# A change to a kernel

A Trainium2 kernel in Tile. Each change is traced through the code before it is run; then its result is given, and at the end why.

## The inputs

From the reference program:

~~~python
D_MODEL = 1024
BATCH = 1
SEQ = 1024
DEPTH = 1
DSA_PATTERNS = ((128, 1), (512, 4), (2048, 16))
DSA_GROUPS = 3
DSA_HEADS = 8
DSA_HEAD_DIM = 64
DSA_WIDTH = DSA_HEADS * DSA_HEAD_DIM
DSA_BLOCK = 128
ROPE_THETA = 10000.0
GDN_HEADS = 8
GDN_KEY_DIM = 64
GDN_VAL_DIM = 64
GDN_K_WIDTH = GDN_HEADS * GDN_KEY_DIM
GDN_V_WIDTH = GDN_HEADS * GDN_VAL_DIM
GDN_CONV = 4
GDN_CHUNK = 64
NORM_EPS = 1e-6
IN_SIZES = (
    DSA_GROUPS * 3 * DSA_WIDTH,
    DSA_WIDTH,
    2 * GDN_K_WIDTH + GDN_V_WIDTH,
    GDN_V_WIDTH,
    GDN_HEADS,
    GDN_HEADS,
    D_MODEL,
    D_MODEL,
)
IN_WIDTH = sum(IN_SIZES)
kernel_name = 'hybrid_dilated_attn_gated_deltanet_block'
_drawn_inputs = setup_inputs
def setup_inputs(seed: int = 0) -> dict:
    key = jax.random.key(seed)
    ks = jax.random.split(key, 12)
    f32 = jnp.float32
    x = jax.random.normal(ks[0], (BATCH, SEQ, D_MODEL), f32)
    norm_w = 1.0 + 0.05 * jax.random.normal(ks[1], (DEPTH, D_MODEL), f32)
    w_in = jax.random.normal(ks[2], (DEPTH, D_MODEL, IN_WIDTH), f32) * D_MODEL ** -0.5
    conv_w = jax.random.normal(ks[3], (DEPTH, GDN_CONV, 2 * GDN_K_WIDTH + GDN_V_WIDTH), f32) * GDN_CONV ** -0.5
    a_log = jnp.log(jax.random.uniform(ks[4], (DEPTH, GDN_HEADS), f32, 1.0, 16.0))
    dt_bias = 0.5 * jax.random.normal(ks[5], (DEPTH, GDN_HEADS), f32)
    gdn_norm_w = 1.0 + 0.05 * jax.random.normal(ks[6], (DEPTH, GDN_VAL_DIM), f32)
    w_up_a = jax.random.normal(ks[7], (DEPTH, DSA_WIDTH, D_MODEL), f32) * DSA_WIDTH ** -0.5
    w_up_b = jax.random.normal(ks[8], (DEPTH, GDN_V_WIDTH, D_MODEL), f32) * GDN_V_WIDTH ** -0.5
    w_out = jax.random.normal(ks[9], (DEPTH, D_MODEL, D_MODEL), f32) * D_MODEL ** -0.5
    final_norm_w = 1.0 + 0.05 * jax.random.normal(ks[10], (D_MODEL,), f32)
    return {'x': x, 'norm_w': norm_w, 'w_in': w_in, 'conv_w': conv_w, 'a_log': a_log,
            'dt_bias': dt_bias, 'gdn_norm_w': gdn_norm_w, 'w_up_a': w_up_a, 'w_up_b': w_up_b,
            'w_out': w_out, 'final_norm_w': final_norm_w}
def setup_inputs(seed=0):
    import zlib
    import numpy as np
    out = dict(_drawn_inputs(seed))
    spreads = {}
    factors = {'gdn_norm_w': 3.654}
    for name, (base, spread) in spreads.items():
        noise = np.random.default_rng([zlib.crc32(name.encode()), seed]).standard_normal(out[name].shape)
        drawn = base * np.exp(spread * noise) if base else spread * noise
        out[name] = jnp.asarray(drawn.astype(out[name].dtype))
    for name, factor in factors.items():
        out[name] = (out[name] * factor).astype(out[name].dtype)
    return out
~~~

## The kernel

This version passes the check below. Parts that the changes do not touch are left out, as marked.

~~~python
from contextlib import ExitStack
from itertools import zip_longest
import numpy as np
import concourse.bass as bass
import concourse.tile as tile
from concourse import mybir
from concourse._compat import with_exitstack
F32 = mybir.dt.float32
F16 = mybir.dt.float16
BF16 = mybir.dt.bfloat16
AF = mybir.ActivationFunctionType
ALU = mybir.AluOpType
AX = mybir.AxisListType
PSUM = bass.MemoryType.PSUM
S = 1024
D = 1024
KT = 8
EPS = 1e-6
H_SCALE = 16.0
W_SCALE = 256.0
P_SCALE = 1.0 / (H_SCALE * W_SCALE)
# ... lines 22 to 31 left out
RUNS7 = 28
SEVENS = ([att_unit(g, hs, w) for g in (1, 0) for hs in range(2) for w in range(2)]
          + [U_GATE + i for i in (0, 6, 7)] + [U_Z + i for i in range(4)])
SOLVE_LATER = 1500
SILU = ((1, 2), (0, 0), (1, 0))
ATT_LEAD = 4
ATT_PACE = (2, 2, 1)
ATT_PACE_LAST = (2, 1, 1)
V_LAG = 14
K_LAG = 4
Q_LAG = (10, 4)
PACE = (4, 3)
UW_LAG = (8, 10, 6)
OB_LAG = 12
ZS = 1
SCAN_LEAD = 6
OG = 2
TURN_LAG = 16
SUMS_AT = (4, 36, 68, 100)
MERGE_TICKS = 5
# ... lines 52 to 57 stand in the diff
def hybrid_block(ctx: ExitStack, tc: tile.TileContext, A):
    nc = tc.nc
    V, SC, PE, GP = nc.vector, nc.scalar, nc.tensor, nc.gpsimd
    def STT(out, in0, scalar, in1, op0, op1, eng=None):
        (eng or V).scalar_tensor_tensor(out, in0, scalar, in1, op0=op0, op1=op1)
    def TT(out, in0, in1, op, eng=None):
        (eng or V).tensor_tensor(out, in0, in1, op)
    ctx.enter_context(tc.manual_schedule(engines={nc.tensor.engine}))
    base = ctx.enter_context(tc.tile_pool(name="base", bufs=1))
    ps = ctx.enter_context(tc.tile_pool(name="ps", bufs=1, space=PSUM))
    def bank(tag, bufs):
        return ps.tile([128, 512], F32, name=f"ps_{tag}", tag=tag, bufs=bufs)
    start = [ctx.enter_context(ExitStack()) for _ in range(2)]
    wst = ctx.enter_context(tc.tile_pool(name="wst", bufs=1))
    sp = start[0].enter_context(tc.tile_pool(name="start", bufs=1))
    spr = start[1].enter_context(tc.tile_pool(name="startr", bufs=1, side="right"))
    xt = sp.tile([128, 4, D], F32, name="xt")
    xs = {i: spr.tile([128, KT, 256], F32, name=f"xs{i}") for i in (2, 3)}
    nwr = spr.tile([128, D], F32, name="nwr")
    def load_xt(t, c):
        cs = slice(512 * c, 512 * c + 512)
        nc.sync.dma_start(out=xt[:, t, cs], in_=A["x"][t * 128:t * 128 + 128, cs])
    def load_x(i):
        for c in range(2):
            nc.sync.dma_start(out=xs[i][:, 4 * c:4 * c + 4], in_=A["xT"][i - 2, :, 4 * c:4 * c + 4])
    for c in range(2):
        load_xt(0, c)
    nc.sync.dma_start(out=nwr, in_=A["nwr"])
    cons = base.tile([128, A["cons"].shape[1]], F32, name="cons")
    nc.sync.dma_start(out=cons[:, :128 + KT], in_=A["cons"][:, :128 + KT])
# ... lines 88 to 92 left out
    normw = part(KT)
    later = part(128)
# ... lines 95 to 103 left out
    hide_b = base.tile([128, 64], BF16, name="hide_b")
    ident_b = base.tile([128, 128], BF16, name="ident_b")
    cw = base.tile([128, 12, 4], F32, name="cw")
    epsc = base.tile([128, 1], F32, name="epsc")
    V.memset(epsc, EPS)
    onec = base.tile([128, 1], F32, name="onec")
    V.memset(onec, 1.0)
    h_hi = base.tile([128, KT, S], F16, name="h_hi", tag="h_hi")
    h_lo = base.tile([128, KT, S], F16, name="h_lo", tag="h_lo")
    nw16 = base.tile([128, KT], F32, name="nw16")
    V.tensor_scalar(nw16, normw, H_SCALE, None, op0=ALU.mult)
    first = base.tile([128, 1], F32, name="first")
    SC.activation(first, epsc, AF.Sqrt)
    last_pe = [None]
    order_only = mybir.DependencyInfo(mybir.DependencyClass.NoSync, mybir.DependencyReason.DATA)
    def in_turn(i):
        if last_pe[0]:
            tc.add_manual_dep(i.ins, last_pe[0], order_only, reason="in turn")
    def load_w(src, c, n=256, eng=None):
        st = wst.tile([128, 4, n], F32, name="wstage", tag="wstage", bufs=2)
        (eng or nc.gpsimd).dma_start(out=st, in_=src[:, 4 * c:4 * c + 4])
        return st
    def w_hi(st, hi, c):
        in_turn(SC.activation(hi[:, 4 * c:4 * c + 4], st, AF.Copy, scale=W_SCALE))
    def w_lo(st, hi, lo, c):
        STT(lo[:, 4 * c:4 * c + 4], st, W_SCALE, hi[:, 4 * c:4 * c + 4], ALU.mult, ALU.subtract)
    def w_tile(n):
        return wst.tile([128, KT, 256], F16, name=n, tag=n, bufs=2)
    def unit_tiles():
        return [w_tile(n) for n in ("whi", "wlo")]
    def mm3_steps(out, w, mov, ks=range(KT), first=True, last=True):
        wh, wl = w
        mh, ml = mov
        ks = list(ks)
        for i, k in enumerate(ks):
            PE.matmul(out, lhsT=wh(k), rhs=mh(k), start=first and i == 0, stop=False, skip_group_check=True)
            PE.matmul(out, lhsT=wh(k), rhs=ml(k), start=False, stop=False, skip_group_check=True)
            last_pe[0] = PE.matmul(out, lhsT=wl(k), rhs=mh(k), start=False, stop=last and i == len(ks) - 1,
                                   skip_group_check=True).ins.name
            yield
    def mm3(*a, **kw):
        for _ in mm3_steps(*a, **kw):
            pass
    def proj(w, ct, hf, out):
        hi, lo = w
        p = bank("mm", 3)
        cs, ts = slice(ct * 128, ct * 128 + 128), slice(hf * 512, hf * 512 + 512)
        n = 0
        for _ in mm3_steps(p, (lambda k: hi[:, k, cs], lambda k: lo[:, k, cs]),
                           (lambda k: h_hi[:, k, ts], lambda k: h_lo[:, k, ts])):
            n += 1
            if n == KT:
                out(p)
            yield
    class Feed:
        def __init__(self):
            self.units, self.done, self.cur, self.late, self.now = [], set(), None, [], 0
        def add(self, name, src, gen):
            self.units.append((name, src, gen))
        def later(self, n, fn):
            self.late.append((self.now + n, fn))
        def ahead(self, i, left):
            if i < len(self.units):
# ... lines 167 to 169 left out
                for at, fn in zip(src.AFTER_SEVEN if busy else src.AFTER, steps):
                    if (RUNS7 if busy else RUNS) - left >= at:
                        fn()
        def lates(self):
            self.now += 1
            due = [fn for n, fn in self.late if n <= self.now]
            self.late = [x for x in self.late if x[0] > self.now]
            for fn in due:
                fn()
        def step(self):
            if self.cur is None:
                if len(self.done) == len(self.units):
                    return False
                _, src, gen = self.units[len(self.done)]
# ... lines 184 to 189 left out
            if self.left == 0:
                assert next(self.cur, "end") == "end"
                self.done.add(self.units[len(self.done)][0])
# ... lines 193 to 195 left out
        def tick(self, n, limit=None):
            for _ in range(n):
                if limit in self.done or not self.step():
                    break
        def until(self, name):
            while name not in self.done:
                assert self.step()
        def flush(self):
            while self.late:
                if not self.step():
                    self.lates()
# ... lines 207 to 212 left out
    class Normal:
        SPLITS, RUNS, AFTER, AFTER_SEVEN = 2, RUNS, (0, 8, 14), (1, 18, 21)
        def __init__(self, src):
            self.src, self.blocks, self.st, self.split_done = src, [], None, 0
        def load(self):
            if self.st is None:
                with tc.high_priority():
                    self.st = [load_w(self.src, c) for c in range(2)]
        def split(self, c):
# ... lines 222 to 225 left out
            if c == 0:
                self.blocks.extend(unit_tiles())
            w_hi(self.st[c], self.blocks[0], c)
            w_lo(self.st[c], *self.blocks, c)
    class Seven:
        SPLITS, RUNS, AFTER, AFTER_SEVEN = 4, RUNS7, (0, 20, 27), (1, 14, 20, 26)
        PAIRS = (("11", "11+21"), ("11+21+22", "12"), ("21+22", "22"), ("11+12+21+22",))
        def __init__(self, unit):
            self.src, self.blocks, self.part, self.split_done = A["w7"][SEVENS.index(unit)], [], {}, 0
        def load(self):
            if self.part:
                return
            with tc.high_priority():
                for n in range(2):
                    st = wst.tile([128, 4, 256], F32, name="wstage", tag="wstage", bufs=2)
                    st = st.rearrange("p a b -> p (a b)").rearrange("p (s n) -> p s n", n=512)
                    nc.gpsimd.dma_start(out=st, in_=self.src[:, 2 * n:2 * n + 2])
                    for j in range(2):
                        self.part["11 21 22 12".split()[2 * n + j]] = st[:, j]
        def split(self, n):
# ... lines 246 to 250 left out
            for b, name in enumerate(self.PAIRS[n]):
                if name not in self.part:
# ... lines 253 to 255 left out
                    in_turn(V.tensor_tensor(self.part[name], self.part[x], self.part[y], ALU.add))
                in_turn(SC.activation(t[:, b, 0], self.part[name], AF.Copy, scale=W_SCALE))
                STT(t[:, b, 1], self.part[name], W_SCALE, t[:, b, 0], ALU.mult, ALU.subtract)
                self.blocks.append([t[:, b, x].rearrange("p (k c) -> p k c", c=128) for x in (0, 1)])
    mov7 = {}
    def by_channel(n, w, p, first):
        hi, lo = mov7[n]
        return mm3_steps(p, (lambda k: w[0][:, k], lambda k: w[1][:, k]), (hi, lo), ks=range(4), first=first)
    def by_token(g):
        def product(n, w, p, first):
            for i in range(4):
                def rows(x):
                    if g == 0:
                        return lambda k: x(k)[:, 128 * i:128 * i + 128]
                    return lambda k: x(k).rearrange("p (n r) -> p r n", r=4)[:, i]
                for _ in mm3_steps(p[:, 128 * i:128 * i + 128], [rows(x) for x in mov7[n]],
                                   [lambda k, x=x: x[:, k] for x in w], ks=range(4), first=first and i == 0):
                    pass
                yield
        return product
    def seven_products(blocks, out, product=by_channel):
        x, q = bank("mm", 3), bank("mm", 3)
        def step(n, p, fn, first=False):
            for i, _ in enumerate(product(n, blocks[n], p, first)):
# ... lines 280 to 282 left out
        def copy(dst, src):
            with tc.high_priority():
                SC.copy(dst, src)
        y, rest = [], []
        def seed_y():
            y.append(bank("mm", 3))
            copy(y[0], x)
        def keep():
            rest.append(wst.tile([128, 512], F32, name="x7", tag="x7", bufs=1))
            copy(rest[0], q)
        yield from step(0, x, seed_y, True)
        yield from step(1, q, keep, True)
        yield from step(2, x, lambda: copy(q, x))
# ... lines 296 to 299 left out
    feed = Feed()
    def add_unit(name, unit, gen, gen7):
        if unit in SEVENS:
            feed.add(name, Seven(unit), gen7)
        else:
            feed.add(name, Normal(A["w"][unit]), gen)
    rr = base.tile([128, 8], F32, name="rr")
    diag = base.tile([128, 2, 128], F32, name="diag", tag="diag", bufs=1)
    def add_squares(i, acc, c):
        eng = GP
        for k in (4 * c, 4 * c + 2):
            dst = acc if k == 0 else sp.tile([128, 2, 256], F32, name="sq", tag="sq", bufs=2)
            SC.activation(dst, xs[i][:, k:k + 2], AF.Square)
            if k:
                TT(acc, acc, dst, ALU.add, eng)
        if c:
            TT(acc[:, 0], acc[:, 0], acc[:, 1], ALU.add, eng)
    def new_acc(i):
        return xt[:, i, 0:512].rearrange("p (a b) -> p a b", a=2)
    def rstd(i, acc):
        pr = bank("G", 2)
# ... lines 321 to 324 left out
        SC.activation(r, pr[:, 0:2], AF.Sqrt, bias=epsc, scale=1.0 / D)
        V.reciprocal(r, r)
        TT(diag, ident[:, None, :].to_broadcast([128, 2, 128]), r[:, :, None].to_broadcast([128, 2, 128]), ALU.mult)
    def spread(i):
        pb = bank("G", 2)
        PE.matmul(pb[:, :256], lhsT=ones, rhs=diag.rearrange("p a b -> p (a b)"), start=True, stop=True)
        return pb
    def scale_x(i, pb, c, eng=None):
        for k in range(4 * c, 4 * c + 4):
            x = xs[i][:, k]
            STT(x, x, nw16[:, k:k + 1], pb[:, :256], ALU.mult, ALU.mult, eng)
    def split_h(i, c, n=4):
        for k in range(4 * c, 4 * c + 4, n):
            x, hl = xs[i][:, k:k + n], [h[:, k:k + n, i * 256:i * 256 + 256] for h in (h_hi, h_lo)]
            SC.copy(hl[0], x)
            TT(hl[1], x, hl[0], ALU.subtract)
    def quarter(p, w, ct, i):
        cs, ts = slice(ct * 128, ct * 128 + 128), slice(i * 256, i * 256 + 256)
        mm3(p[:, i % 2 * 256:i % 2 * 256 + 256], (lambda k: w[0][:, k, cs], lambda k: w[1][:, k, cs]),
            (lambda k: h_hi[:, k, ts], lambda k: h_lo[:, k, ts]), first=(i % 2 == 0))
    def rstd_rows(t):
        for c in range(2):
            junk = sp.tile([128, 2, 256], F32, name="sq", tag="sq", bufs=2).rearrange("p a b -> p (a b)")
            SC.activation(junk, xt[:, t, 512 * c:512 * c + 512], AF.Square, accum_out=ss[:, 2 * t + c:2 * t + c + 1])
        s0, s1 = ss[:, 2 * t:2 * t + 1], ss[:, 2 * t + 1:2 * t + 2]
        SC.activation(s0, s0, AF.Identity, bias=epsc, scale=1.0 / D)
        SC.activation(s1, s1, AF.Sqrt, bias=s0, scale=1.0 / D)
        V.reciprocal(s1, s1)
# ... lines 353 to 361 left out
    def split_rows(t, pts, cs=(0, 1)):
        for c in cs:
            p = pts[c].rearrange("p (k n) -> p k n", k=4)
            hi, lo = [h[:, 4 * c:4 * c + 4, t * 128:t * 128 + 128] for h in (h_hi, h_lo)]
            SC.activation(hi, p, AF.Copy, scale=H_SCALE)
            STT(lo, p, H_SCALE, hi, ALU.mult, ALU.subtract)
    def rows_product(ps_, w, t, c):
        ts = slice(t * 128, t * 128 + 128)
# ... lines 370 to 388 left out
    ss = base.tile([128, 8], F32, name="ss0")
# ... lines 390 to 452 left out
        for ct in range(2):
# ... lines 454 to 463 left out
    sums = {n: [sums_p.tile([128, 4, 512], F16, name=f"sum{n}{x}") for x in "hl"] for n in (1, 2, 4, 5)}
# ... lines 465 to 473 left out
    def rope_evict(p, ct, offset=None, rest=None):
        with tc.high_priority(offset=offset):
# ... lines 476 to 481 left out
    def rope_half(g, pt, hf, ab, offset=0):
        d = DIL[g]
        ts = slice(hf * 512, hf * 512 + 512)
        with tc.high_priority(offset=offset):
# ... lines 486 to 561 left out
    def v_unit(g, tiles):
# ... lines 563 to 584 left out
        def gen7(w):
            vs = start()
            def out(c, hf, p, rest):
                cs = slice(128 * c, 128 * c + 128)
# ... lines 589 to 602 left out
    def att_run(g, hs, ts, pace):
# ... lines 604 to 606 left out
        if (g, hs) == sets[-1]:
            room = ap.tile([128, 2048], F32, name="osbs", tag="Ks", bufs=2)
# ... lines 609 to 611 left out
        def blocks(j):
            if g == 2:
                return [j]
            first = j == 0 if g == 0 else j % 2 == 0
            return [j] if first else [j - 1, j]
        def scores(s):
# ... lines 618 to 625 left out
            ks = slice(kb[0] * 128, kb[0] * 128 + 128 * nk)
# ... lines 627 to 641 left out
            for u in range(2):
                hd = 2 * u + par
                SC.activation(P[:, u, :128 * nk], P[:, u, :128 * nk], AF.Exp, bias=osb[:, 256 + hd:257 + hd],
                              scale=-1.0, accum_out=osb[:, 260 + hd:261 + hd])
        def turn(s):
# ... lines 647 to 716 left out
        SC.activation(f, sml, AF.Exp, scale=-1.0)
# ... lines 718 to 742 left out
    sig = {}
    gsp = {}
    gpool = [rp, "ro", 2]
    def gate_unit(i, out):
        br, u = ("a", i) if i < 4 else ("b", i - 4)
# ... lines 748 to 760 left out
    def gate_spill(br, dt, hf, p, rest=None):
        if (br, dt) not in gsp:
            gsp[br, dt] = tc.dram_tile([128, S], F32, name=f"gsp{br}{dt}")
        t = gpool[0].tile([128, 512], F32, name="gst", tag=gpool[1], bufs=gpool[2])
# ... lines 765 to 767 left out
        SC.activation(t, p, AF.Tanh, scale=0.5 * P_SCALE)
# ... lines 769 to 774 left out
    def sums_of_h(k):
        x = {}
        for i in range(2):
            for j in range(2):
                x[i, j] = rp.tile([128, 512], F32, name="hx", tag=f"rt{j + 1}" if i == 0 else "ro", bufs=1 if i == 0 else 2)
                ts = slice(512 * j, 512 * j + 512)
# ... lines 781 to 785 left out
        for n, t in ((4, x[0, 0]), (1, x[0, 1]), (2, x[1, 1]), (5, x[1, 0])):
            hi, lo = [y[:, k] for y in sums[n]]
# ... lines 788 to 814 left out
        left = sum(u.RUNS for _, u, _ in feed.units[len(feed.done):names.index(("v",) + nxt) + 1])
# ... lines 816 to 820 left out
    kp = ctx.enter_context(tc.tile_pool(name="keys", bufs=1))
    kT = [kp.tile([128, 16, 64], F32, name=f"kT{c}", tag="kT", bufs=4) for c in range(4)]
# ... lines 823 to 825 left out
    def conv_unit(hb, what, dst_of, then=None):
        def gen(w):
            for c in range(2):
                cidx = 4 * what + 2 * hb + c
                dst = dst_of(c)
                last = []
# ... lines 832 to 873 left out
    for t in range(8):
        tk = slice(t * 128, t * 128 + 128)
# ... lines 876 to 888 left out
    V.tensor_scalar(beta, beta, 1.0, None, op0=ALU.add)
# ... lines 890 to 892 left out
    SC.activation(tmpa, tmpa, AF.Exp, scale=-1.0)
    SC.activation(tmpa, tmpa, AF.Ln, bias=onec)
# ... lines 895 to 903 left out
    for c2 in range(2):
        V.tensor_scalar(gx[:, :, c2], gg, half_ind[:, c2:c2 + 1], None, op0=ALU.mult)
    def over_chunks():
        pg = bank("G", 2)
# ... lines 908 to 915 left out
        SC.copy(hi4, pg[:, 192:256].rearrange("p (a t h) -> p a t h", a=2, t=8))
        ggf = gg.rearrange("p t h -> p (t h)")
        PE.matmul(pg[:, 0:64], lhsT=upto, rhs=ggf, start=False, stop=True, skip_group_check=True)
        PE.matmul(pg[:, 64:128], lhsT=later, rhs=ggf, start=False, stop=True, skip_group_check=True)
# ... lines 920 to 923 left out
    feed.later(PG_LAG, over_chunks)
    feed.tick(ATT_LEAD)
    feed.run(att_run(*sets[-1], tiles[sets[-1]], ATT_PACE_LAST))
    feed.flush()
# ... lines 928 to 931 left out
    gp = gctx.enter_context(tc.tile_pool(name="gdn", bufs=1, side="right"))
# ... lines 933 to 935 left out
    E, MT = [], []
    for hb in range(2):
        E.append(gp.tile([128, 8, 2, 2, 64], F32, name=f"E{hb}"))
        MT.append(gp.tile([128, 8, 2, 2, 64], F32, name=f"MT{hb}"))
# ... lines 940 to 954 left out
    def rnorm(dst, ssum, post):
        SC.activation(ssum, ssum, AF.Sqrt, bias=epsc)
        V.reciprocal(dst, ssum)
        if post != 1.0:
            V.tensor_scalar(dst, dst, post, None, op0=ALU.mult)
    def heads_h2(x):
        return x.rearrange("p t (q e) -> p t e q", e=2)
    def decay(hb):
        gh = heads_h2(gg[:, :, 4 * hb:4 * hb + 4])
        for t in range(8):
            if hb == 0 and t < 2:
                if t == 0:
                    room = wst.tile([128, 512], F32, name="x7", tag="x7", bufs=1)
                gm = room[:, 256 * t:256 * t + 256].rearrange("p (e q i) -> p e q i", e=2, q=2)
# ... lines 969 to 973 left out
            p = bank("G", 2)
            PE.matmul(p[:, :256], lhsT=later, rhs=gm.rearrange("p a b c -> p (a b c)"), start=True, stop=False)
# ... lines 976 to 982 left out
    def keep_keys(hb, t0, p):
        with tc.high_priority():
            SC.copy(key_rows(hb, t0 // 4)[:, t0 % 4:t0 % 4 + 2], p.rearrange("p (t h c) -> p t h c", t=2, c=64))
    def spill_keys(hb):
        hs = slice(4 * hb, 4 * hb + 4)
        for g in range(2):
            ts = slice(4 * g, 4 * g + 4)
            k = key_rows(hb, g)
            kd = p2_.tile([128, 4, 4, 64], F32, name="kd", tag="T1p", bufs=1)
            TT(kd, k, bc(eGl[:, ts, hs], 64), ALU.mult)
            nc.sync.dma_start(out=kd_d[ts, :, hs].rearrange("t p h c -> p t h c"), in_=kd)
            TT(k, k, bc(bgk[:, ts, hs], 64), ALU.mult)
            nc.sync.dma_start(out=kb_d[hb][:, ts], in_=k)
    def sumsq(hb, src, dst, take=None):
        for t0 in range(0, 8, 2):
            p = bank("S", 2)
# ... lines 999 to 1005 left out
            with tc.high_priority():
                SC.activation(p, p, AF.Square)
                V.tensor_reduce(dst[:, t0:t0 + 2], p.rearrange("p (t h c) -> p t h c", t=2, c=64), AX.X, ALU.add)
            feed.tick(2)
    def pairs(hb, src, dst):
        for t0 in (0, 4):
            ps2 = [bank(n, 2) for n in ("GG", "SS")[t0 // 4]]
            for tt in range(4):
                for c in range(2):
                    for h2, c2 in ((0, 0), (1, 1), (0, 1), (1, 0)):
                        rows = slice(64 * h2, 64 * h2 + 64)
                        ch = 2 * (t0 + tt) + c2
                        o = (tt * 2 + c) * 64
                        PE.matmul(ps2[h2][64 * c2:64 * c2 + 64, o:o + 64], lhsT=kT[2 * hb + c][rows, ch],
                                  rhs=src[2 * hb + c][rows, ch], start=(tt == 0 and c == 0), stop=True,
                                  skip_group_check=True)
            for h2 in range(2):
                fl = lambda x: x[:, t0:t0 + 4, h2].rearrange("p t q i -> p t (q i)")
                with tc.high_priority():
                    TT(fl(dst), ps2[h2].rearrange("p (t m) -> p t m", t=4), fl(E[hb]), ALU.mult)
            feed.tick(PAIR_TICKS)
    def keys_side(hb):
        hsl = slice(4 * hb, 4 * hb + 4)
        sumsq(hb, kT, kss, keep_keys)
# ... lines 1030 to 1033 left out
        packs.append(pack[:, 0].rearrange("p t h -> p (t h)"))
        for i, x in enumerate((brk, rk)):
            V.tensor_copy(pack[:, i].rearrange("p t (e q) -> p t e q", e=2), heads_h2(x[:, :, hsl]))
        pairs(hb, kT, MT[hb])
        spill_keys(hb)
        m_d = tc.dram_tile([4, 32, 32, 32], F32, name=f"m_d{hb}")
        for kb in range(4):
# ... lines 1041 to 1044 left out
        pp = bank("G", 2)
        PE.transpose(pp[0:64, 0:128], pack.rearrange("p a t h -> p (a t h)"), ident)
        packT = p2_.tile([64, 128], F32, name="packT", tag="packT", bufs=1)
        SC.copy(packT, pp[0:64, 0:128])
# ... lines 1049 to 1055 left out
    def solve(hb, m_d, bsc):
# ... lines 1057 to 1063 left out
        for k in range(31):
# ... lines 1065 to 1069 left out
            TT(X[:, :k + 1, k + 1:], X[:, :k + 1, k + 1:], tv, ALU.subtract)
        TT(X, X, bsc[:, 1, None, :].to_broadcast([128, 32, 32]), ALU.mult)
        T1 = p2_.tile([128, 32, 32], F32, name="T1", tag="As", bufs=1)
        V.tensor_scalar(T1, X.rearrange("p j i -> p i j"), -1.0, None, op0=ALU.mult)
# ... lines 1074 to 1079 left out
        for kb in range(4):
# ... lines 1081 to 1087 left out
    def merge(hb, T1p, bsp):
        U = MT[hb]
        flat = U.rearrange("p t e q i -> p (t e q) i")
        def left(g):
            py = bank("S", 2)
# ... lines 1093 to 1100 left out
            for c2 in range(2):
                r = slice(64 * c2 + 32, 64 * c2 + 64)
                with tc.high_priority():
                    TT(Y[r], py[r].rearrange("p (n i) -> p n i", i=32), bc(bsp[r, 16 * g:16 * g + 16], 32), ALU.mult)
            Ys[g] = Y
        def right(g):
            pu, Y = bank("O", 1), Ys[g]
# ... lines 1108 to 1114 left out
            for c2 in range(2):
                r = slice(64 * c2, 64 * c2 + 32)
                with tc.high_priority():
                    SC.copy(flat[r, 16 * g:16 * g + 16, 32:64], pu[r].rearrange("p (n i) -> p n i", i=32))
        Ys = {}
        for _ in left(0):
            pass
        feed.tick(MERGE_TICKS)
        for _ in zip_longest(left(1), right(0)):
            pass
        feed.tick(MERGE_TICKS)
        for _ in right(1):
            pass
    def state_parts(hb):
        def load(g):
            ts = slice(4 * g, 4 * g + 4)
# ... lines 1131 to 1133 left out
            nc.sync.dma_start(out=rv, in_=rv_d[ts, :, 4 * hb:4 * hb + 4].rearrange("t p h v -> p t h v"))
            nc.sync.dma_start(out=kb, in_=kb_d[hb][:, ts])
# ... lines 1136 to 1138 left out
        for g in range(2):
            if g and not hb:
                loads.append(load(g))
                feed.tick(UW_LAG[0])
            rv, kb = loads[g]
            ts = slice(4 * g, 4 * g + 4)
            pu, pw = [[bank(n, 2), bank(n, 2)] for n in "GS"]
            for n in range(8):
                t, q, o = n // 2, n % 2, n * 64
                for x in range(2):
                    for r, e in ((0, 0), (1, 1), (0, 1), (1, 0)):
                        rs = slice(64 * r, 64 * r + 64)
# ... lines 1151 to 1159 left out
            for x, ps2 in enumerate((pu, pw)):
                for r in range(2):
                    c2 = r ^ hb
                    uw = p2_.tile([128, 4, 2, 64], F32, name="uw", tag="rv", bufs=3)
                    with tc.high_priority():
                        SC.copy(uw, ps2[r].rearrange("p (t q i) -> p t q i", q=2, i=64))
                    if x:
                        nc.sync.dma_start(out=w_d[ts, c2, :, 2 * hb:2 * hb + 2].rearrange("t p q i -> p t q i"), in_=uw)
                    else:
                        for b in range(2):
                            nc.sync.dma_start(out=u_d[ts, 64 * r:64 * r + 64, c2, b ^ r].rearrange("t p q i -> p t q i"),
                                              in_=uw[64 * b:64 * b + 64])
            yield
    def values(hb):
        def then(c, vT):
            h0 = 4 * hb + 2 * c
            def turn(t0):
                p = bank("O", 1)
# ... lines 1178 to 1181 left out
                with tc.high_priority():
                    TT(rv, p.rearrange("p (t h v) -> p t h v", t=4, v=64),
                       bc(beta[:, t0:t0 + 4, h0:h0 + 2], 64), ALU.mult)
                nc.sync.dma_start(out=rv_d[t0:t0 + 4, :, h0:h0 + 2].rearrange("t p h v -> p t h v"), in_=rv)
            feed.later(V_LAG, lambda: turn(0))
            feed.later(V_LAG + V_GAP, lambda: turn(4))
        conv_unit(hb, 2, lambda c: p2_.tile([128, 16, 64], F32, name="vT", tag="vT", bufs=2), then)
    for hb in range(2):
        values(hb)
        gate_unit(3 + hb, gate_spill)
    for hb in range(2):
        conv_unit(hb, 0, lambda c, hb=hb: qT[2 * hb + c],
                  lambda c, q, hb=hb: nc.sync.dma_start(out=q_d[2 * hb + c], in_=q))
    gate_unit(5, gate_spill)
    side, solved, packs = [], [], []
    for hb in range(2):
        decay(hb)
        side.append(keys_side(hb))
        with tc.high_priority(offset=-SOLVE_LATER):
            solved.append(solve(hb, *side[hb]))
    feed.until(("gdn", 1, 2))
# ... lines 1203 to 1209 stand in the diff
                with tc.high_priority():
                    take(br, 2 * u + c, hf, p, rest)
            yield from seven_products(w, out)
        feed.add(("z", br, u), Seven(U_Z + 2 * (br == "b") + u), gen)
    def z_silu(out, p, rest):
        if rest is not None:
            STT(out, p, -1.0, rest, ALU.mult, ALU.subtract)
            p = out
        SC.activation(out, p, AF.Silu, scale=P_SCALE)
    def z_now(br, ct, hf, p, rest):
        ts = slice(hf * 512, hf * 512 + 512)
        gate = late[0].tile([128, 512], F32, name="zs", tag="zs", bufs=ZS)
        z_silu(gate, p, rest)
        oa = late[0].tile([128, 512], F32, name="oa", tag="oa", bufs=2)
# ... lines 1224 to 1230 stand in the diff
    def z_keep(br, ct, hf, p, rest):
        if ct not in zs:
            zs[ct] = late[1].tile([128, S], F32, name=f"zb{ct}", tag="oTb", bufs=5)
        z_silu(zs[ct][:, hf * 512:hf * 512 + 512], p, rest)
    for u in range(2):
        z_unit("a", u, z_now)
    for u in range(2):
# ... lines 1238 to 1243 stand in the diff
            for c in range(2):
# ... lines 1245 to 1255 stand in the diff
                        p = bank("S", 2) if bi == 0 else bank("mm", 3)
                        for i, _ in enumerate(mm3_steps(
                                p, (lambda k: wh[:, k, cs], lambda k: wl[:, k, cs]),
                                (lambda k: osp[br, k - 4 * bi][:, 0, ts], lambda k: osp[br, k - 4 * bi][:, 1, ts]),
                                ks=range(4 * bi, 4 * bi + 4))):
                            if i == 3:
                                STT(sig[br, dt][:, ts], sig[br, dt][:, ts], 1.0, p, ALU.add, ALU.mult)
# ... lines 1263 to 1271 stand in the diff
        up_unit(u)
    def spill(hb):
        for t0 in (0, 4):
            nc.sync.dma_start(out=a_d[hb][:, t0:t0 + 4],
                              in_=E[hb][:, t0:t0 + 4].rearrange("p t e q i -> p t (e q i)"))
    def state_side(hb):
        parts = state_parts(hb)
        next(parts)
        merge(hb, solved[hb], packs[hb])
        feed.tick(UW_LAG[1])
        for _ in parts:
            feed.tick(UW_LAG[2])
    state_side(0)
    for hb in range(2):
        feed.until(("gdn", hb, 0))
        feed.tick(Q_LAG[hb])
        pairs(hb, qT, E[hb])
        spill(hb)
        sumsq(hb, qT, rq[:, :, 4 * hb:4 * hb + 4])
        if hb == 0:
            state_side(1)
    feed.until(("gate", 5))
    assert not feed.late
    pctx.close()
    fp = ctx.enter_context(tc.tile_pool(name="fin", bufs=1))
    late.append(fp)
    gpool[:] = fp, "gst", 2
# ... lines 1299 to 1301 left out
    fpb = ctx.enter_context(tc.tile_pool(name="finb", bufs=1))
    late.append(fpb)
# ... lines 1304 to 1306 left out
    def rows(b):
        return slice(64 * b, 64 * b + 64)
    order = [(hb, j) for j in range(4) for hb in range(2)]
    for t in range(8):
# ... lines 1311 to 1329 left out
        for c2 in range(2):
            ch = 2 * t + c2
            ov = ob[:, t, 4 * c2:4 * c2 + 4]
            if ch:
                pwq = [bank("S", 2), bank("S", 2)]
# ... lines 1335 to 1341 left out
                with tc.high_priority():
                    for e in range(2):
                        TT(vn[:, c2, e], un[:, c2, e], hv(pwq[e][:, :128]), ALU.subtract)
# ... lines 1345 to 1352 left out
            pS = [bank("G", 2), bank("G", 2)]
# ... lines 1354 to 1358 left out
            with tc.high_priority():
                for hb in range(2):
                    sv = Sb[:, 2 * hb:2 * hb + 2]
                    TT(sv, sv, hv(pS[hb][:, :128]), ALU.add)
            feed.tick(PACE[1])
        po = bank("G", 2)
        for c2 in range(2):
            for n, (hb, j) in enumerate(order):
# ... lines 1367 to 1370 left out
        TT(obt, obt, hv(po), ALU.add)
        sq = cp.tile([128, 8, 64], F32, name="sq", tag="sq", bufs=1)
        SC.activation(sq, obt, AF.Square)
        V.tensor_reduce(oss[:, t], sq, AX.X, ALU.add)
# ... lines 1375 to 1377 left out
    STT(fac, fac, 1.0 / 64.0, oss, ALU.mult, ALU.mult)
    SC.activation(fac, fac, AF.Sqrt, bias=epsc)
    V.reciprocal(fac, fac)
# ... lines 1381 to 1384 left out
    for ct in range(4):
        for hf in range(2):
            ts = slice(hf * 512, hf * 512 + 512)
            ps2 = [bank("G", 2), bank("S", 2)]
            hb, h0 = ct // 2, ct % 2 * 2
            for t in range(4):
                for b in range(2):
                    c2 = b ^ hb
                    PE.transpose(ps2[b][:, 64 * t:64 * t + 64],
                                 ob[rows(b), 4 * hf + t, 4 * c2 + h0:4 * c2 + h0 + 2].rearrange("p h v -> p (h v)"),
                                 ident[rows(b), rows(b)])
            zv = zs[ct][:, ts].rearrange("p (t c i) -> p t c i", c=2, i=64)
            for b in range(2):
                zc = zv[:, :, b ^ hb]
                STT(zc, ps2[b][:, :256].rearrange("p (t i) -> p t i", i=64), gnw, zc, ALU.mult, ALU.mult)
            if ("b", ct) not in osp:
                osp["b", ct] = fpb.tile([128, 2, S], F16, name=f"osb{ct}", tag="oTb", bufs=5)
            n = osp["b", ct]
            sc = H_SCALE
            SC.activation(n[:, 0, ts], zs[ct][:, ts], AF.Copy, scale=sc)
            STT(n[:, 1, ts], zs[ct][:, ts], sc, n[:, 0, ts], ALU.mult, ALU.subtract)
            feed.tick(2)
    feed.until(("gate", 6))
    feed.tick(1)
    cctx.close()
# ... lines 1410 to 1463 stand in the diff
    same = (p[:, None] // 64) == (p[None, :] // 64)
    i64 = np.arange(64)
    cols = [
        same & (p[:, None] > p[None, :]),
        same & (p[:, None] <= p[None, :]),
        np.ones((128, 128)),
        (p[:, None] // 64) == np.arange(2)[None, :],
        (p[:, None] % 64) <= i64[None, :],
        np.where(i64[None, :] < (p[:, None] % 64), -30000.0, 0.0),
    ]
    cons = np.concatenate([np.asarray(c, f) for c in cols], axis=1)
    inv = (f(10000.0) ** (-np.arange(0, 64, 2, dtype=f) / f(64))).astype(f)
    ang = (np.arange(S, dtype=f)[:, None] * inv[None, :]).astype(f).astype(np.float64)
    sc = H_SCALE * P_SCALE
    tabs = np.stack([np.tile(np.cos(ang).T, (4, 1)), np.tile(np.sin(ang).T, (4, 1))], axis=1) * sc
    q = p[:, None]
    k = p[None, :]
    prev = np.where(k >= q, 0.0, NEG)
    diag = np.where(k <= q, 0.0, NEG)
    blk = np.where((k <= q) & ((q - k) % 2 == 0), 0.0, NEG)
    amask = np.concatenate([prev, diag, blk], axis=1)
    return cons, np.ascontiguousarray(tabs.astype(f)), np.ascontiguousarray(amask.astype(f))
def _columns():
    units = []
    for g in range(3):
        for hs in range(2):
            for what in range(3):
                b = g * 1536 + what * 512
                heads = [b + h * 64 for h in range(4 * hs, 4 * hs + 4)]
                if what < 2:
                    units.append([h + d for h in heads for d in range(32)] + [h + d for h in heads for d in range(32, 64)])
                else:
                    units.append(list(range(b + hs * 256, b + hs * 256 + 256)))
    for hb in range(2):
        for what in range(3):
            b = 5120 + what * 512 + hb * 256
            units.append(list(range(b, b + 256)))
# ... lines 1501 to 1503 left out
def _seven(w):
    blk = {f"{i + 1}{j + 1}": w[:, 4 * j:4 * j + 4, 128 * i:128 * i + 128].reshape(128, 512)
           for i in range(2) for j in range(2)}
    order = "11 21 22 12".split()
    return np.stack([blk[n] for n in order], axis=1)
def _layout(x, norm_w, w_in, conv_w, a_log, dt_bias, gdn_norm_w, w_up_a, w_up_b, w_out, final_norm_w):
    c = np.ascontiguousarray
    x, w_in = np.asarray(x)[0], np.asarray(w_in)[0]
    cons, tabs, amask = _constants()
    rows = lambda v: np.broadcast_to(np.asarray(v).reshape(1, -1), (128, np.asarray(v).size))
    cons = np.concatenate([
        np.eye(128, dtype=np.float32),
        np.asarray(norm_w)[0].reshape(KT, 128).T,
        cons,
        np.asarray(conv_w)[0].reshape(4, 12, 128).transpose(2, 1, 0).reshape(128, 48),
        rows(np.asarray(a_log)[0]),
        rows(np.asarray(dt_bias)[0]),
        np.tile(np.asarray(gdn_norm_w)[0], 2).reshape(128, 1),
    ], axis=1)
    wk = w_in.reshape(KT, 128, -1)
    w = np.stack([wk[:, :, cols].transpose(1, 0, 2) for cols in _columns()])
    up = np.concatenate([np.asarray(w_up_a)[0], np.asarray(w_up_b)[0]], axis=0)
    unit = lambda m: m.reshape(KT, 128, 4, 256).transpose(2, 1, 0, 3)
    return {
        "xT": c(x.T.reshape(KT, 128, 4, 256).transpose(2, 1, 0, 3)[2:]),
        "x": c(x),
        "cons": c(cons),
        "nwr": c(rows(norm_w)),
        "tabs": tabs,
        "amask": amask,
        "w": c(w),
# ... lines 1535 to 1541 stand in the diff
    import concourse.bacc as _bacc
    from concourse.bass_utils import run_bass_kernel_spmd as _run
    arrays = _layout(**inputs)
    nc = _bacc.Bacc("TRN2", target_bir_lowering=False, num_devices=1)
    aps = {n: nc.dram_tensor(f"in_{n}", a.shape, mybir.dt.from_np(a.dtype), kind="ExternalInput").ap()
           for n, a in arrays.items()}
    aps["out"] = nc.dram_tensor("out_0", (S, D), F32, kind="ExternalOutput").ap()
    with tile.TileContext(nc) as tc:
        hybrid_block(tc, aps)
    r = _run(nc, [{f"in_{n}": a for n, a in arrays.items()}], core_ids=[0])
    return r.results[0]["out_0"].reshape(1, S, D)
~~~

## The check

Each version is built for the chip and then run in the instruction-level simulator with its race detector on. The run must end, and the outputs must be finite and agree with the reference within bounds. A version can fail by a data race, a semaphore race, a deadlock, NaN or inf, wrong values, a read of memory that it has not written, or a refusal by the build. The simulator fills memory that was never written with NaN and refuses most reads of bytes that still belong to an earlier tile. Tile gives a tile its slot at its first write; tiles of one tag take their slots in the order in which the code first writes them, while other ready work may be reordered; a deadlock over slots is found when the kernel is built.

## Change 1, to the kernel above

~~~diff
--- before.py
+++ after.py
@@ -52,6 +52,7 @@
 V_GAP = 8
 GM_LAG = 2
 PG_LAG = 20
+WO_LAG = 18
 PAIR_TICKS = 4
 M_LAG = 12
 @with_exitstack
@@ -1203,7 +1204,7 @@
     feed.tick(M_LAG)
     osp = {}
     zs = {}
-    late, m16, wo16 = [], [], []
+    late = []
     def z_unit(br, u, take):
         def gen(w):
             def out(c, hf, p, rest):
@@ -1224,7 +1225,7 @@
         nc.sync.dma_start(out=oa, in_=oa_d[ct, :, ts])
         STT(gate, gate, H_SCALE, oa, ALU.mult, ALU.mult)
         if (br, ct) not in osp:
-            osp[br, ct] = late[1].tile([128, 2, S], F16, name=f"os{br}{ct}")
+            osp[br, ct] = late[1].tile([128, 2, S], F16, name=f"os{br}{ct}", tag=f"os{br}{ct}", bufs=1)
         n = osp[br, ct]
         SC.copy(n[:, 0, ts], gate)
         TT(n[:, 1, ts], gate, n[:, 0, ts], ALU.subtract)
@@ -1238,6 +1239,50 @@
         z_unit("b", u, z_keep)
     for i in (6, 7):
         gate_unit(i, gate_spill)
+    M_SCALE = 0.5 * P_SCALE * H_SCALE
+    m7, wo7 = [], {}
+    def split_wo(kk, sts):
+        b11, b12, b21, b22 = [st[:, j] for st in sts for j in range(2)]
+        def put(n, x):
+            hi, lo = [y[:, kk] for y in wo7[n]]
+            in_turn(SC.activation(hi, x, AF.Copy, scale=W_SCALE))
+            STT(lo, x, W_SCALE, hi, ALU.mult, ALU.subtract)
+        put(0, b11)
+        in_turn(V.tensor_tensor(b11, b11, b12, ALU.subtract))
+        put(4, b11)
+        TT(b12, b22, b12, ALU.subtract)
+        put(1, b12)
+        put(6, b22)
+        STT(b22, b22, -1.0, b11, ALU.mult, ALU.subtract)
+        put(2, b22)
+        put(3, b21)
+        STT(b21, b22, -1.0, b21, ALU.mult, ALU.subtract)
+        put(5, b21)
+    def m_parts(k, hf):
+        def tiles_of_pair(dt):
+            return sig["a", dt][:, hf * 512:hf * 512 + 512].rearrange("p (a b i) -> p a b i", a=2, b=2)
+        kk = k % 4
+        x = tiles_of_pair(kk)
+        x0, x1 = x[:, :, 0], x[:, :, 1]
+        def put(n, y):
+            hi, lo = [m7[hf][n][:, l, kk].rearrange("p (a i) -> p a i", a=2) for l in range(2)]
+            SC.activation(hi, y, AF.Copy, scale=M_SCALE)
+            STT(lo, y, M_SCALE, hi, ALU.mult, ALU.subtract)
+        if k < 4:
+            put(0, x0)
+            TT(x0, x0, x1, ALU.add)
+            put(1, x0)
+            return
+        y = tiles_of_pair(k)
+        y0, y1 = y[:, :, 0], y[:, :, 1]
+        TT(x0, x0, y1, ALU.add)
+        put(2, x0)
+        put(3, y0)
+        TT(x1, x1, y1, ALU.add)
+        put(4, x1)
+        put(5, y1)
+        TT(y0, y0, x0, ALU.add)
+        put(6, y0)
     def up_unit(u):
         def gen(w):
             wh, wl = w
@@ -1245,11 +1290,14 @@
                 dt = 2 * u + c
                 cs = slice(c * 128, c * 128 + 128)
                 if c == 0:
-                    us = slice(u * 256, u * 256 + 256)
+                    sts = []
                     for n in range(2):
                         with tc.high_priority():
-                            st = load_w(A["w_out"][u], n)
-                        feed.later(14 + 8 * n, lambda st=st, n=n: (w_hi(st, wo16[0][:, :, us], n), w_lo(st, wo16[0][:, :, us], wo16[1][:, :, us], n)))
+                            st = wst.tile([128, 4, 256], F32, name="wstage", tag="wstage", bufs=2)
+                            st = st.rearrange("p a b -> p (a b)").rearrange("p (j n) -> p j n", n=512)
+                            nc.gpsimd.dma_start(out=st, in_=A["w_out"][u, :, 2 * n:2 * n + 2])
+                            sts.append(st)
+                    feed.later(WO_LAG, lambda: split_wo(u, sts))
                 for hf in range(2):
                     ts = slice(hf * 512, hf * 512 + 512)
                     for bi, br in enumerate("ab"):
@@ -1263,9 +1311,8 @@
                             if i == 3 and bi:
                                 m = sig["a", dt][:, ts]
                                 TT(m, m, sig["b", dt][:, ts], ALU.add)
-                                sc = 0.5 * P_SCALE * H_SCALE
-                                SC.activation(m16[0][:, dt, ts], m, AF.Copy, scale=sc)
-                                STT(m16[1][:, dt, ts], m, sc, m16[0][:, dt, ts], ALU.mult, ALU.subtract)
+                                if hf == 0:
+                                    m_parts(dt, 0)
                             yield
         feed.add(("up", u), Normal(A["w_up"][u]), gen)
     for u in range(4):
@@ -1410,54 +1457,102 @@
     gs_.close()
     sums_.close()
     fp2 = ctx.enter_context(tc.tile_pool(name="fin2", bufs=1))
-    NR = 8
-    turn = [0]
-    def ring(name):
-        turn[0] += 1
-        if turn[0] % 2:
-            return kp.tile([128, 16, 64], F32, name=name, tag="kT", bufs=4).rearrange("p a b -> p (a b)")
-        return fp2.tile([128, S], F32, name=name, tag="sg2", bufs=4)
+    def token_tile(name):
+        return fp2.tile([128, S], F32, name=name, tag="sgb", bufs=4)
     for dt in range(8):
+        if dt == 4:
+            feed.until(("gate", 7))
+        if dt < 4:
+            sig["a", dt] = kp.tile([128, 16, 64], F32, name=f"sga{dt}", tag="kT", bufs=4).rearrange("p a b -> p (a b)")
+        else:
+            sig["a", dt] = fp2.tile([128, S], F32, name=f"sga{dt}", tag="sga", bufs=4)
+        sig["b", dt] = token_tile(f"sgb{dt}")
         for br in "ab":
-            if len(sig) == NR:
-                feed.until(("gate", 7))
-            sig[br, dt] = ring(f"sg{br}{dt}")
             nc.sync.dma_start(out=sig[br, dt], in_=gsp[br, dt])
-    m16.extend(base.tile([128, KT, S], F16, name=f"m{n}", tag=f"h_{n}") for n in ("hi", "lo"))
-    wo16.extend(fp2.tile([128, KT, D], F16, name=f"wo{n}") for n in range(2))
+    room = [base.tile([128, KT, S], F16, name=f"m{n}", tag=f"h_{n}").rearrange("p k s -> p (k s)") for n in ("hi", "lo")]
+    m7.append([room[n // 4][:, 2048 * (n % 4):2048 * (n % 4) + 2048].rearrange("p (l k i) -> p l k i", l=2, i=256)
+               for n in range(7)])
+    for n in range(7):
+        wo7[n] = [fp2.tile([128, 4, 512], F16, name=f"wo{n}{l}") for l in "hl"]
     feed.until(("up", 3))
+    feed.flush()
+    m7.append([late[1].tile([128, 2, S], F16, name=f"mb{n}", tag=f"osa{n}" if n < 4 else "oTb",
+                            bufs=1 if n < 4 else 5).rearrange("p l (k i) -> p l k i", i=256) for n in range(7)])
     fw = fp2.tile([128, D], F32, name="fw")
     nc.sync.dma_start(out=fw, in_=A["fnw"])
-    for t in range(8):
-        tk = slice(t * 128, t * 128 + 128)
-        xr = ring("xr")
-        nc.sync.dma_start(out=xr, in_=A["x"][tk])
-        ss = fp2.tile([128, 4], F32, name="ss", tag="ss", bufs=2)
-        junk = ring("junk")
-        y = ring("y") if t == 7 else xr
-        edges = (0, 512, 896, 1024) if t == 7 else (0, 512, 1024)
-        for c, (c0, c1) in enumerate(zip(edges, edges[1:])):
-            cs = slice(c0, c1)
-            p = bank("mm", 3)[:, :c1 - c0]
-            mm3(p, (lambda k: m16[0][:, k, tk], lambda k: m16[1][:, k, tk]),
-                (lambda k: wo16[0][:, k, cs], lambda k: wo16[1][:, k, cs]))
-            STT(xr[:, cs], p, P_SCALE, xr[:, cs], ALU.mult, ALU.add)
-            SC.activation(junk[:, :c1 - c0], xr[:, cs], AF.Square, accum_out=ss[:, min(c, 1):min(c, 1) + 1])
+    class Tokens:
+        def __init__(self, t):
+            self.t, self.tk, self.n = t, slice(t * 128, t * 128 + 128), 0
+            self.x = token_tile("xr")
+            nc.sync.dma_start(out=self.x, in_=A["x"][self.tk])
+            self.ss = fp2.tile([128, 4], F32, name="ss", tag="ss", bufs=4)
+        def add(self, p, cs, sign=1.0):
+            STT(self.x[:, cs], p, sign * P_SCALE, self.x[:, cs], ALU.mult, ALU.add)
+        def square(self, cs):
+            junk = late[0].tile([128, 512], F32, name="junk", tag="gst", bufs=2)
+            c = min(self.n, 1)
+            SC.activation(junk[:, :cs.stop - cs.start], self.x[:, cs], AF.Square, accum_out=self.ss[:, c:c + 1])
             if c:
-                TT(ss[:, 0:1], ss[:, 0:1], ss[:, 1:2], ALU.add)
-            if t == 7:
-                TT(y[:, cs], xr[:, cs], fw[:, cs], ALU.mult)
-        r = ss[:, 3:4]
-        SC.activation(ss[:, 2:3], ss[:, 0:1], AF.Sqrt, bias=epsc, scale=1.0 / D)
-        V.reciprocal(r, ss[:, 2:3])
-        if t < 7:
-            STT(xr, xr, r, fw, ALU.mult, ALU.mult)
-            nc.sync.dma_start(out=A["out"][tk], in_=xr)
-        else:
-            V.tensor_scalar(y[:, :640], y[:, :640], r, None, op0=ALU.mult)
-            nc.sync.dma_start(out=A["out"][tk, :640], in_=y[:, :640])
-            SC.activation(y[:, 640:], y[:, 640:], AF.Copy, scale=r)
-            nc.scalar.dma_start(out=A["out"][tk, 640:], in_=y[:, 640:])
+                TT(self.ss[:, 0:1], self.ss[:, 0:1], self.ss[:, 1:2], ALU.add)
+            self.n += 1
+        def norm(self):
+            SC.activation(self.ss[:, 2:3], self.ss[:, 0:1], AF.Sqrt, bias=epsc, scale=1.0 / D)
+            V.reciprocal(self.ss[:, 3:4], self.ss[:, 2:3])
+            return self.ss[:, 3:4]
+        def finish(self):
+            r = self.norm()
+            STT(self.x, self.x, r, fw, ALU.mult, ALU.mult)
+            nc.sync.dma_start(out=A["out"][self.tk], in_=self.x)
+    for pair in range(4):
+        hf, ps_ = pair // 2, slice(pair % 2 * 128, pair % 2 * 128 + 128)
+        if pair == 1:
+            for k in range(8):
+                m_parts(k, 1)
+        rows_ = [Tokens(2 * pair + i) for i in range(2)]
+        x, q, y = [bank("mm", 3) for _ in range(3)]
+        def product(n, p, first=False, cs=slice(0, 512)):
+            mb, wb = m7[hf][n], wo7[n]
+            mm3(p[:, cs], (lambda k: mb[:, 0, k, ps_], lambda k: mb[:, 1, k, ps_]),
+                (lambda k: wb[0][:, k, cs], lambda k: wb[1][:, k, cs]), ks=range(4), first=first, last=True)
+        def half(j, cs=slice(0, 512)):
+            return slice(512 * j + cs.start, 512 * j + cs.stop)
+        with tc.high_priority():
+            product(0, x, True)
+            SC.copy(y, x)
+            product(1, q, True)
+            for j in (1, 0):
+                rows_[1].add(q, half(j), -1.0)
+            product(2, x)
+            SC.copy(q, x)
+            product(3, y)
+            rows_[0].add(y, half(0))
+            rows_[0].square(half(0))
+            product(4, q)
+            rows_[1].add(q, half(1), -1.0)
+            rows_[1].square(half(1))
+            product(5, x)
+            rows_[1].add(x, half(0), -1.0)
+            rows_[1].square(half(0))
+            rows_[1].finish()
+            if pair < 3:
+                product(6, q)
+                rows_[0].add(q, half(1))
+                rows_[0].square(half(1))
+                rows_[0].finish()
+        if pair == 3:
+            last = rows_[0]
+            o = fp2.tile([128, S], F32, name="y", tag="sga", bufs=4)
+            TT(o[:, :512], last.x[:, :512], fw[:, :512], ALU.mult)
+            for cs in (slice(0, 384), slice(384, 512)):
+                product(6, q, cs=cs)
+                last.add(q[:, cs], half(1, cs))
+                last.square(half(1, cs))
+                TT(o[:, half(1, cs)], last.x[:, half(1, cs)], fw[:, half(1, cs)], ALU.mult)
+            r = last.norm()
+            V.tensor_scalar(o[:, :640], o[:, :640], r, None, op0=ALU.mult)
+            nc.sync.dma_start(out=A["out"][last.tk, :640], in_=o[:, :640])
+            SC.activation(o[:, 640:], o[:, 640:], AF.Copy, scale=r)
+            nc.scalar.dma_start(out=A["out"][last.tk, 640:], in_=o[:, 640:])
 def _constants():
     f = np.float32
     p = np.arange(128)
@@ -1535,7 +1630,7 @@
         "w7": c(np.stack([_seven(w[u]) for u in SEVENS])),
         "w_ba": c(wk[:, :, 7168:7184].transpose(1, 0, 2)),
         "w_up": c(unit(up)),
-        "w_out": c(unit(np.asarray(w_out)[0])),
+        "w_out": c(np.asarray(w_out)[0].reshape(2, 4, 128, 2, 512).transpose(1, 2, 0, 3, 4).reshape(4, 128, 4, 512)),
         "fnw": c(rows(final_norm_w)),
     }
 def kernel(**inputs):
~~~

### Trace

1. Hunks in order.
- `WO_LAG = 18` is added. `m16`/`wo16` go, and `osp` tiles get explicit tags `osa0..3`, `bufs=1`.
- `split_wo`, `m_parts`, `m7` and `wo7` are added. They use the `wstage`, `wo*` and `h_hi`/`h_lo` buffers.
- `up_unit` loads `w_out` as four 512-column blocks in two `wstage` tiles. It calls `m_parts(dt, 0)` in place of the plain split.
- The tail changes `ring` to tags `kT`, `sga` and `sgb`. `m7[0]` lies in the `h_hi`/`h_lo` slots, `m7[1]` in `osa*`/`oTb`, and seven products run per token pair over three `mm` banks.
- The `w_out` host layout changes.

2. Host layout. `reshape(2, 4, 128, 2, 512).transpose(1, 2, 0, 3, 4)` has axes (kk, p, k half, column half, 512), and the last reshape gives j = 2*khalf + chalf. DMA n takes j = 2n, 2n+1. So `b11, b12, b21, b22` are the blocks in that order; names and rows agree.

3. Weight blocks. wo7[0] = B11, [4] = B11-B12, [1] = B22-B12, [6] = B22. `STT(b22, b22, -1.0, b11, ...)` gives B12-B11-B22 for [2]. [3] = B21, and [5] = B11-B12+B22-B21.

4. Activation blocks, with x0 = A11, x1 = A21, y0 = A12, y1 = A22. m7: [0] A11, [1] A11+A21, [2] A11+A21+A22, [3] A12, [4] A21+A22, [5] A22, [6] the sum of all four. For k >= 4, `x` is `sig["a", k-4]`, whose x0 already holds A11+A21 from the earlier call, as needed.

5. Do the sums give the product?
- P0+P3 = C11.
- P0+P2+P4+P6 = A11B12+A12B22 = C12.
- P0+P2+P4 + P1 = -(A21B12+A22B22), added with sign -1: C22.
- P0+P2+P5 + P1 = -(A21B11+A22B21), added with sign -1: C21.

The algebra is right, and fp16 sums of four terms stay small.

6. Is `y` accumulated where the bits are set? `SC.copy(y, x)` sets no bit, and `product(3, y)` runs with start=False. The Trainium skill's PSUM page says such a matmul adds only where an earlier matmul left the bit set. Each earlier use of an `mm` bank in the up units writes all 512 columns on 128 partitions. In later pairs the bank's last opener is a full `product(0, x, True)` or `product(1, q, True)`. The partial `product(6, q, cs=cs)` never starts a group, so no bits are cleared. `q` is opened by product 1 before `SC.copy(q, x)` overwrites it.

7. Slots of `mm`: first writes go x, y, q per pair, and the previous three all end in `rows_` adds that need no later bank. PE runs in code order and product 6 of pair p precedes product 0 of pair p+1. No cycle.

8. Slots of `sgb`: sgb0..3 fill four slots, and sgb4 waits for sgb0, whose last read is the add in up unit 0. That unit needs a0, b0, whose DMAs are written first, and weights on the gpsimd queue. Eight `xr` tiles follow, two per pair, released by `finish`. `kT` holds sga0..3; `sga` holds sga4..7, then `o` in pair 3, after `m_parts(k, 1)` in pair 1 has ended their use.

9. `wstage`: `split_wo` holds both tiles until lag 18. Whichever of the next unit's load and this one comes first, each split depends only on a PE instruction already passed. The lambda's `sts` is local to one generator and never rebound. `feed.until(("up", 3))` finishes the last split before the products.

10. Half 1: `m_parts(k, 1)` for k = 0..7 runs in pair 1, and `m7[1]` is first read in pair 2. `osa0..3` and three `oTb` slots are last read by up unit 3. Written before read.

11. `square`: for token tile 14 it is called for half 0 (n=0, column 0), then 384 and 128 columns (column 1 each time, added once each). The sum covers 1024 columns. `finish` is skipped for it and `norm` is called instead. `V.reciprocal` reads a column just written.

12. Space. The growth is large: `wo16` was 32 KiB and the 14 `wo` tiles of `[128, 4, 512]` F16 are 14 * 4096 = 57344 bytes. `sg2` took 16384; `sga` plus `sgb` take 32768. Net growth is 40 KiB. All pools below are entered on `ctx`, so they are open together at the end.

13. In bytes per partition, from printed lines:
- base: `h_hi` + `h_lo` 32768; `cons` 715 columns = 2860; `diag` 1024; `ident_b`, `hide_b`, `cw` 576. Total 37228.
- wst: `wstage` 2 * 4096, `whi` and `wlo` 4 * 4096, `x7` 2048. Total 26624.
- keys: `kT` 4 * 4096 = 16384.
- fin: `zs` 2048, `oa` 4096, `gst` 4096. Total 10240.
- finb: `osa0..3` 16384, `oTb` 5 * 4096 = 20480. Total 36864.
- fin2: 57344 + 32768 + `fw` 4096 + `ss` about 128. Total 94336.

The sum is 221676 bytes, about 216.5 KiB.

14. Is that over the limit? The Trainium skill's SBUF page gives 224 KiB active less 16 KiB of descriptor scratch, about 208 KiB = 212992 bytes. The sum is over by 8684 bytes. The old version, 40 KiB less, sits at about 176.5 KiB and fits.

15. Could a pool be gone? `wst` still feeds the up weights, `kp` gives `sga0..3`, `late[0]` gives `junk`, `late[1]` gives `m7[1]`, and `base` gives `room`. None is closed. Could tags share? The `wo{n}{l}` names are distinct and all are read in every pair, so they must coexist. The left-out lines can only add tiles to these pools. The one escape is a limit above 208 KiB.

16. Weighing. Algebra, PSUM bits, slot order and read-before-write all close. The sum of live pools exceeds the stated usable size on every schedule, and would be met at the build before any run. The forecast is a refusal for lack of SBUF space; a pass would need a builder that grants more than 216.5 KiB.

Verdict before the run: the build refuses it (chance of passing: 36 in 100).

### Result

The version was refused by the build.

~~~text
ValueError: Not enough space for pool "fin2" with 92.125 kb per partition, max_allocated=0 in MemoryType.SB. There was 81.78125 kb per partition left
  Pool allocated at kernel.py:1459
  line 1645, in kernel: hybrid_block(tc, aps)
~~~

## Trying a fix

Steps 13 and 14 found this. The message's 92.125 kb is their 94336 bytes of `fin2`, and 81.78125 kb was left, so 10.34375 kb must go. `room` has an unused eighth 4 KiB slot, and `oTb` can take one `wo` tile and `fw`: 12 KiB together.

~~~diff
--- before.py
+++ after.py
@@ -1473,11 +1473,13 @@
     m7.append([room[n // 4][:, 2048 * (n % 4):2048 * (n % 4) + 2048].rearrange("p (l k i) -> p l k i", l=2, i=256)
                for n in range(7)])
-    for n in range(7):
+    for n in range(6):
         wo7[n] = [fp2.tile([128, 4, 512], F16, name=f"wo{n}{l}") for l in "hl"]
+    wo7[6] = [room[1][:, 6144:8192].rearrange("p (k i) -> p k i", i=512),
+              late[1].tile([128, 4, 512], F16, name="wo6l", tag="oTb", bufs=5)]
     feed.until(("up", 3))
     feed.flush()
     m7.append([late[1].tile([128, 2, S], F16, name=f"mb{n}", tag=f"osa{n}" if n < 4 else "oTb",
                             bufs=1 if n < 4 else 5).rearrange("p l (k i) -> p l k i", i=256) for n in range(7)])
-    fw = fp2.tile([128, D], F32, name="fw")
+    fw = late[1].tile([128, D], F32, name="fw", tag="oTb", bufs=5)
     nc.sync.dma_start(out=fw, in_=A["fnw"])
     class Tokens:
~~~

`fin2` falls to 80.125 kb, under 81.78125, and no other pool grows. `oTb` is now exactly full: four `osb` tiles plus `wo6l` during the up units, then `wo6l`, `fw` and `mb4` to `mb6`. `fw` waits for up unit 3, already earlier in PE order, so no cycle appears. `m7[0]` ends at element 6144 of `room[1]`. The remaining risk is a fault in slots or values that the refusal hid. Chance of passing: 82 in 100.

The patched version passed the check.

The run confirms that the pools now fit and that no hidden fault stops the check; it was not run on a chip. The patch cures the fault for the check: three tiles really share slots already paid for. All seven products remain. It gives up an early load of `fw`, which now waits for an `osb` slot. Three `sgb` slots in place of four might free the 4 KiB of `fw` instead; that was not tried. No hunk was tested alone.

## Why change 1 failed

The rule, from the message and the code, is that a pool's slots must fit beside all pools still open when it is entered. Before the change, `fin2` needed only 53312 bytes: two `wo` tiles of 16384 bytes, four `sg2` slots, `fw` and two `ss` slots. That modest sum protected these lines, whatever the order of the work.

On a chip. The build refuses this version, so no program exists and nothing reaches a chip.

The trace in hindsight. The forecast was right, and for the true cause. Steps 12 to 14 decided it. Step 13's other pools sum to 127340 bytes; against the 208 KiB limit the message implies 129248, the 1908 more being likely small and left-out tiles. So the real excess is 10592 bytes, not step 14's "over by 8684 bytes".

Step 11 is false in "token tile 14": `Tokens(2 * pair + i)` with pair 3 and i 0 gives t = 6. Step 10 does not show that "three `oTb` slots are last read by up unit 3": only four `osb` tiles share five slots, so one slot is likely last read as a `zb` tile, and the code of the failing version does not say which three slots `m7[1]` takes. Step 8's "released by `finish`" is false for one of the eight `xr` tiles: in pair 3 `rows_[0]` never calls `finish`. Step 6 does not show that in later pairs "the bank's last opener" is product 0 or 1. The code does not say which slot `y` takes. If `y` comes back to its own slot, the last opener there is from before the pairs. The bits are set either way, because the matmuls of an up unit in an `mm` bank write all 512 columns.

The result settles step 15's doubt about a larger limit. The patched version's pass bears out that space was what stopped this change in the check.

To carry over. When a change adds or enlarges tiles in any SBUF pool, add up in bytes that pool and every SBUF pool open together with it, and compare the total with the usable 208 KiB or so per partition.
